# A change to a kernel

A Trainium2 kernel in raw Bass for eight cores. Each change is traced through the code before it is run; then its result is given, and at the end why.

## The inputs

From the reference program:

~~~python
D_MODEL = 1024
BATCH = 1
SEQ = 512
DEPTH = 1
NORM_EPS = 1e-6
RW_HEADS = 8
RW_HEAD_DIM = 64
RW_WIDTH = RW_HEADS * RW_HEAD_DIM
DECAY_LORA = 64
AAA_LORA = 64
GATE_LORA = 160
RW_GN_EPS = 64e-5
RW_SHIFT_WIDTH = 3 * RW_WIDTH + DECAY_LORA + AAA_LORA + GATE_LORA
MLA_HEADS = 8
QK_NOPE = 64
QK_ROPE = 32
V_DIM = 64
Q_LORA = 384
KV_LORA = 256
ROPE_BASE = 10000.0
Q_BLOCK = 128
ATTN_SCALE = 1.0 / math.sqrt(QK_NOPE + QK_ROPE)
IN_WIDTH = RW_SHIFT_WIDTH + Q_LORA + KV_LORA + QK_ROPE + 2 * D_MODEL
PEER_HEADS = 8
N_KEYS = 128
N_EXPERTS = N_KEYS * N_KEYS
PEER_TOPK = 16
D_QUERY = 256
TOKEN_BLOCK = 128
kernel_name = "hybrid_rwkv7_mla_peer_block"
~~~

The reference program's inputs, by name, type and shape, before any split over the cores:

~~~text
x: float32 [1, 512, 1024]
positions: int32 [1, 512]
norm1_w: float32 [1024]
w_in: float32 [1024, 4544]
rw_mu: float32 [1824]
rw_w0: float32 [512]
rw_w2: float32 [64, 512]
rw_a0: float32 [512]
rw_a2: float32 [64, 512]
rw_g2: float32 [160, 512]
rw_k_k: float32 [512]
rw_k_a: float32 [512]
rw_r_k: float32 [8, 64]
rw_ln_w: float32 [512]
rw_ln_b: float32 [512]
rw_w_o: float32 [512, 1024]
mla_q_norm_w: float32 [384]
mla_w_uq: float32 [384, 768]
mla_kv_norm_w: float32 [256]
mla_w_ukv: float32 [256, 1024]
mla_qn_nope_w: float32 [64]
mla_qn_pe_w: float32 [32]
mla_kn_nope_w: float32 [64]
mla_kn_pe_w: float32 [32]
mla_w_o: float32 [512, 1024]
w_out: float32 [1024, 1024]
norm2_w: float32 [1024]
peer_w_query: float32 [1024, 2048]
peer_sub_keys: float32 [8, 2, 128, 128]
peer_u: float32 [16384, 1024]
peer_v: float32 [16384, 1024]
~~~

## The kernel

This version passes the check below. Parts that the changes do not touch are left out, as marked.

~~~python
from contextlib import ExitStack
import numpy as np
import concourse.bass as bass
from concourse import mybir
F32 = mybir.dt.float32
F16 = mybir.dt.float16
I32 = mybir.dt.int32
U32 = mybir.dt.uint32
ALU = mybir.AluOpType
ACT = mybir.ActivationFunctionType
AX = mybir.AxisListType
NCORES = 8
P = 128
T = 512
# ... lines 15 to 18 left out
RT = RW // P
C = 64
NCH = T // C
NPR = NCH * RT
HALF = [slice(0, 64), slice(64, 128)]
GN_EPS = 64e-5
Q_LORA, KV_LORA, ROPE = 384, 256, 32
# ... lines 26 to 35 left out
OWN = slice(T - C, T)
# ... lines 37 to 51 left out
def constant_array():
# ... lines 53 to 61 left out
    half = ROPE // 2
# ... lines 63 to 82 left out
    def link(ins):
        n[0] += 1
        ins.then_inc(sem, 1)
        eng.wait_ge(sem, n[0])
    return link
def diagonal(bd, e):
    return bd[HALF[e], :, HALF[e]]
# ... lines 90 to 93 left out
def phase_trunk(nc, k, io):
    ps, own, small = k.ps, OWN, k.small
    fold, ident, ones, head_ones = map(k.const, ("fold_twice", "ident", "ones", "head_ones"))
    fold = fold[:, 0:C]
    head_of = head_ones[:, ::C]
    rope = slice(0, ROPE)
# ... lines 100 to 109 left out
    w2a2, narrow_w = k.view(26, [RW]), {"kpe": k.view(28, [KT, ROPE]), "gd1": k.view(31, [KT, ROPE])}
    raw_own, diff_own, sg, rk = k.view(30, [2, C + 2]), k.view(30 + 132 / 256, [C]), k.view(25, [2, C]), k.view(24, [RT, C])
    kp_own, keep = k.bonus, small[:, 96:100]
    key, v, kvd, kpe, qd = k.key, k.v, k.kvd, k.kpe, k.qd
# ... lines 114 to 117 left out
    bt, kt = k.view(162.25, [NPR, C]), k.view(178.25, [NPR, C])
    GR = 4
    GP = NPR // GR
    AakT, Kt = ([k.view(base + 2 * s, [GP, C]) for s in range(2)] for base in (64, 80))
    Vt = [k.view(88, [GP, C]), k.view(38, [GP, C])]
    ArkT, ArbT, Vt_last = k.view(20, [RT, C]), k.view(24, [RT, C]), k.view(50, [RT, C])
    KV, Bt, RV = k.view(90, [NPR, C]), k.view(114, [NPR, C]), k.view(130, [NPR, C])
    AabT, A_level = k.view(98, [NPR, C]), [k.view(kb, [NPR, C]) for kb in (8, 40, 106, 122, 154.25)]
    Tm, TmT, X = k.view(0, [NPR, C]), k.view(186.25, [NPR, C]), [k.view(138 + 2 * s, [GP, C]) for s in range(2)]
    ST, W, R, SA, tmp = *(k.view(52 + n, [RT, C]) for n in range(4)), k.view(44, [RT, C])
    K, V = k.view(162.25, [PAIRS, T]), k.view(170.25, [TT, HEADS * NOPE])
    down_sq, k_sq = k.view(122, [KVT, T]), [k.view(26, [T]), k.view(194.25, [T])]
    w_ukv, w_uqn, w_uqp = k.view(72, [KVT, 2 * HEADS * NOPE]), k.view(80, [QT, HEADS * NOPE]), k.view(86, [QT, HEADS * ROPE])
# ... lines 131 to 137 stand in the diff
    y_state, y, dev, dev_sq, yn, yg = (k.view(kb, [RT, C]) for kb in (53, 44, 54, 46, 47, 36))
    y_sum, y_mean, y_var, y_sd, y_rstd = (small[:, 100 + 4 * n:104 + 4 * n] for n in range(5))
    gates, mla_part, rwkv_part, mixed, mixedT = k.view(32, [2, T]), k.view(38, [T]), k.view(138, [T]), k.view(140, [T]), k.view(142, [RT, P])
    xo = k.view(16, [KT, C])
    w_gate = [k.view(kb, [2 * D]) for kb in (56, 178.25, 98, 8, 72, 80, 106, 122)]
# ... lines 143 to 146 left out
    tile_dst = {"wa": wa, "kpe": kpe, "gd0": sg[:, 0], "gd1": sg[:, 1]}
# ... lines 148 to 151 left out
    for j in range(KVT):
        tile_dst[f"kv{j}"] = kvd[:, j]
# ... lines 154 to 169 left out
    def level_mask(name, rows, n):
        m = k.const(name)[rows]
        return m.unsqueeze(1).to_broadcast([m.shape[0], n, C])
    def group(x, g):
        return x[:, g * GP:(g + 1) * GP]
    def bank(n, rows=slice(0, P), cols=GP * C):
        return ps[rows, n, 0:cols].rearrange("p (n t) -> p n t", t=C)
# ... lines 177 to 183 stand in the diff
    with nc.Block() as block:
        S = lambda names: map(k.sem, names.split())
        x_ld, w_ld, gate_ld, w_out_ld = ([k.sem(f"{name}{s}") for s in range(n)] for name, n in (
            ("x_ld", KT // 2), ("w_ld", NRAW), ("gate_ld", KT), ("w_out_ld", KT // 2)))
        small_ld, lora_ld, ukv_ld, up_ld, mask_ld, w_b_ld, w_a_ld = S(
# ... lines 189 to 201 left out
        kK_done, V_done, bB_done, RV_done, KV_done, own_pairs_done = S(
            "kK_done V_done bB_done RV_done KV_done own_pairs_done")
        ak_out, K_out, Vt_out, ab_out, B_out, RV_out, KV_out, ark_out = S(
            "ak_out K_out Vt_out ab_out B_out RV_out KV_out ark_out")
        level_ready, t_out, tt_out, x_done, x_out, t_done, vlast_out = S(
            "level_ready t_out tt_out x_done x_out t_done vlast_out")
# ... lines 208 to 213 left out
        mla_pe, MLA_PE = k.sem("mla_pe"), in_order("down_sums kv_columns kpe_columns kpe_swap q_up qpe_up q_sums qpe_sums qpe_swap")
        mla_act, MLA_ACT = k.sem("mla_act"), in_order("kvd_squares qd_squares kpe_squares kvd_sd kpe_sd qd_sd q_out qpe_out k_sd q_sd qpe_sd")
        mla_dve, MLA_DVE = k.sem("mla_dve"), in_order("down_inverse kvd0 kvd1 qd0 qd1 qd2 kpe_normed kpe k_inverse q qpe_normed qpe")
# ... lines 217 to 220 left out
        def _(sp):
# ... lines 222 to 225 left out
            sp.dma_start(pos[rope], io["positions"].to_broadcast([ROPE, T])).then_inc(small_ld, 16)
            for n, name in enumerate(streamed):
# ... lines 228 to 230 left out
                if n == NRAW - 1:
                    sp.dma_start(w2a2[0:64], io["rw_w2"]).then_inc(lora_ld, 16)
                    sp.dma_start(w2a2[64:128], io["rw_a2"]).then_inc(lora_ld, 16)
                    sp.dma_start(narrow_w["kpe"], io["w_kpe"]).then_inc(lora_ld, 16)
# ... lines 235 to 243 left out
            sp.wait_ge(KV_done, GR)
            sp.dma_start(w_uqn, io["w_uq_nope"]).then_inc(up_ld, 16)
            sp.wait_ge(RV_done, GR)
# ... lines 247 to 256 left out
            sp.wait_ge(mla_pe, MLA_PE["qpe_up"])
# ... lines 258 to 260 left out
            for b in range(2):
                sp.dma_start(k.norm2_rows[HALF[b]], io["norm2_rows"][b:b + 1].to_broadcast([C, T])).then_inc(mask_ld, 16)
# ... lines 263 to 278 left out
            def query_load(l):
                for half in range(2):
                    sp.dma_start(k.w_q[l][half], io["w_q"][l, half]).then_inc(k.w_q_ld[l], 16)
# ... lines 282 to 295 left out
        def _(pe):
            def project(n):
# ... lines 298 to 302 left out
                for f in range(KT):
# ... lines 304 to 306 left out
                    for w, xs in ((w_hi, x_hi), (w_hi, x_lo), (w_lo, x_hi)):
                        last = pe.matmul(ps[0:m, 1 + n % NB, 0:cols.stop - cols.start], w[:, n % NPART, f, 0:m], xs[:, f, cols],
                                         start=f == 0 and w is w_hi and xs is x_hi, stop=f == KT - 1 and w is w_lo)
                last.then_inc(tile_done, 1)
            def columns_of(rows_, out):
                return pe.matmul(out, rows_.to_broadcast([P, out.shape[0]]), ident, start=True, stop=True)
# ... lines 313 to 318 left out
            for t in range(TT):
                last = columns_of(small[:, t:t + 1], ps[:, 7, t * P:(t + 1) * P])
            last.then_inc(rstd_done, 1)
            def down_sums():
                pe.wait_ge(mla_act, MLA_ACT["kpe_squares"])
# ... lines 324 to 327 left out
                for t in range(TT):
                    pe.matmul(ps[:, 7, TT + t:TT + t + 1], kpe_sq[rope, t * P:(t + 1) * P], ones[rope, 0:1], start=True, stop=True)
                for f in range(QT):
                    last = pe.matmul(ps[:, 7, C:2 * C], ones, q_down_sq[:, f], start=f == 0, stop=f == QT - 1)
                last.then_inc(mla_pe, 1)
# ... lines 333 to 349 stand in the diff
                    pe.wait_ge(lora_ld, 96)
                    pe.wait_ge(tw_ready, 1)
                    for j in range(RT):
                        pe.matmul(ps[:, 4 + j], w2a2[0:64, j * P:(j + 1) * P], wa[0:64], start=True, stop=True).then_inc(z_done, 1)
                if name == "k2":
# ... lines 355 to 364 left out
                if name == "r3":
                    pe.wait_ge(inv_ready, 1)
                    for j in range(RT):
                        for t in range(TT):
                            at_ = 8 + (t * RT + j) * 2
                            for e in range(2):
                                last = columns_of(small[:, at_ + e:at_ + e + 1], ps[HALF[e], 4 + j, t * P:(t + 1) * P])
# ... lines 372 to 379 left out
            pe.wait_ge(rk_ready, RT)
            pe.wait_ge(out_ready, NT - 1)
            pe.matmul(ps[:, 2, 0:RT * C], head_ones, rk.rearrange("p j t -> p (j t)"), start=True, stop=True).then_inc(rk_done, 1)
            def products(bank_, stationary, moving, n, s_at, m_at):
                for q in range(n):
# ... lines 385 to 390 stand in the diff
            pe.wait_ge(at_ready, RT)
            pe.wait_ge(kt_ready, 1)
            pe.wait_ge(rt_own_ready, 1)
            pe.wait_ge(bt_ready, 1)
            products(5, kt, k.rt, RT, LAST * RT, 0).then_inc(own_pairs_done, 1)
            products(6, bt, k.rt, RT, LAST * RT, 0).then_inc(own_pairs_done, 1)
            down_sums()
            pe.wait_ge(g_out, 1)
            pe.wait_ge(out_ready, NT)
            for g in range(GR):
# ... lines 401 to 422 stand in the diff
                if g:
# ... lines 424 to 434 stand in the diff
                    pe.wait_ge(V_done, GR)
                    pe.wait_ge(Vt_out, GR)
                    pe.wait_ge(RV_out, GR)
                if j >= 2:
                    pe.wait_ge(k_out, j - 1)
                for f in range(KVT):
                    last = pe.matmul(ps[:, 4 + j % 2], w_ukv[:, f, j * P:(j + 1) * P], kvd[:, f], start=f == 0, stop=f == KVT - 1)
# ... lines 442 to 449 left out
            def q_up():
# ... lines 451 to 455 left out
                last.then_inc(mla_pe, 1)
            def qpe_up():
                pe.wait_ge(k_out, PAIRS - 1)
                for h in range(HEADS):
                    for f in range(QT):
                        last = pe.matmul(ps[rope, 4, h * C:(h + 1) * C], w_uqp[:, f, h * ROPE:(h + 1) * ROPE], qd[:, f], start=f == 0, stop=f == QT - 1)
                last.then_inc(mla_pe, 1)
            def q_sums():
                pe.wait_ge(mla_act, MLA_ACT["q_out"])
                pe.matmul(ps[:, 7, 0:RT * C], head_ones, qn_sq.rearrange("p j t -> p (j t)"), start=True, stop=True).then_inc(mla_pe, 1)
                pe.wait_ge(mla_act, MLA_ACT["qpe_out"])
                pe.wait_ge(k_out, PAIRS)
                pe.matmul(ps[rope, 5], k.const("pe_ones")[rope], qpe_sq[rope].rearrange("p h t -> p (h t)"), start=True, stop=True).then_inc(mla_pe, 1)
            def k_columns(j):
                if j == 0:
                    pe.wait_ge(mla_dve, MLA_DVE["k_inverse"])
                    pe.wait_ge(mla_act, MLA_ACT["qpe_out"])
                if j >= 2:
                    pe.wait_ge(k_ready, j - 1)
                for t in range(TT):
                    at_ = 48 + (j * TT + t) * 2
                    for e in range(2):
                        last = columns_of(small[:, at_ + e:at_ + e + 1], ps[HALF[e], 4 + 2 * (j % 2), t * P:(t + 1) * P])
                last.then_inc(k_inv_done, 1)
            def qpe_swap():
                pe.wait_ge(mla_dve, MLA_DVE["qpe_normed"])
                pe.wait_ge(mla_act, MLA_ACT["qpe_sd"])
                pe.matmul(ps[rope, 7], k.const("rope_swap")[rope], qpe[rope].rearrange("p h t -> p (h t)"), start=True, stop=True).then_inc(mla_pe, 1)
            def v_tile(t):
                if t == 0:
                    pe.wait_ge(ukv_ld, 16)
                    pe.wait_ge(mla_dve, MLA_DVE["qd2"])
                    pe.wait_ge(KV_out, GR)
                elif t == 1:
                    pe.wait_ge(mla_dve, MLA_DVE["kpe"])
                else:
                    pe.wait_ge(v_out, t - 1)
                for f in range(KVT):
                    last = pe.matmul(ps[:, 6 + t % 2], kvd[:, f, t * P:(t + 1) * P], w_ukv[:, f, HEADS * NOPE:], start=f == 0, stop=f == KVT - 1)
# ... lines 495 to 512 left out
            def first_product(n):
# ... lines 514 to 521 left out
                products(n % 2, A_level[level], Tm, GP, g * GP, g * GP).then_inc(x_done, 1)
            def second_product(m):
                g = m % GR
                pe.wait_ge(x_out, m + 1)
                pe.wait_ge(tt_out, m + 1)
                if m >= NX + 2:
                    pe.wait_ge(tt_out, GR + m - 1)
                elif m >= 2:
                    pe.wait_ge(t_out, GR + m - 1)
# ... lines 531 to 536 stand in the diff
                    last = products(2 + m % 2, X[m % 2], TmT, GP, 0, g * GP)
                last.then_inc(t_done, 1)
            for n in range(NX + GR + LAG):
                if n < NX + GR:
                    first_product(n)
# ... lines 542 to 544 left out
            def gate_piece(n):
                f, side = divmod(n, 2)
# ... lines 547 to 550 left out
                if n == 1:
                    pe.wait_ge(mla_dve, MLA_DVE["qpe"])
                for b in range(2):
                    at_ = side * D + b * T
                    last = pe.matmul(ps[HALF[b], 6 + side], xo[:, f], w_gate[f][:, at_:at_ + T], start=f == 0, stop=f == KT - 1)
                last.then_inc(gate_done, 1)
            def scores(j):
                if j == 0:
                    pe.wait_ge(mla_dve, MLA_DVE["q"])
                    pe.wait_ge(k_ready, PAIRS)
                    pe.wait_ge(mla_dve, MLA_DVE["kpe"])
                    pe.wait_ge(mla_dve, MLA_DVE["qpe"])
# ... lines 563 to 565 left out
                pe.matmul(ps[:, 4], qpe[rope, 2 * j:2 * j + 2].rearrange("p h t -> p (h t)"), kpe[rope], start=False, stop=True).then_inc(s_scored, 1)
# ... lines 567 to 587 left out
            for c in range(NCH):
# ... lines 589 to 591 left out
                if c:
                    pe.wait_ge(s_out, c)
                    products(0, at, ST, RT, c * RT, 0).then_inc(r_done, 1)
                    gate_piece(next(pieces))
                    pe.wait_ge(r_out, c)
                products(1, TmT, R if c else RV, RT, c * RT, 0).then_inc(sa_done, 1)
# ... lines 598 to 601 left out
                if c < LAST:
# ... lines 603 to 605 left out
                    products(2, Bt, SA, RT, c * RT, 0).then_inc(s_done, 1)
# ... lines 607 to 612 left out
            pe.wait_ge(vlast_out, 1)
# ... lines 614 to 620 left out
            products(2, ArbT, SA, RT, 0, 0).then_inc(tail_pe, 1)
# ... lines 622 to 638 left out
            for half, bank_ in ((0, 5), (1, 0)):
                pe.wait_ge(tail_dve, TAIL_DVE[f"mixed{half}"])
# ... lines 641 to 658 left out
        def _(act):
            def split_hi(n):
# ... lines 661 to 670 left out
                act.activation(w_hi[:, n % NPART, :, 0:tile_m(name)], tile_raw(name), ACT.Copy, scale=SCALE).then_inc(w_hi_ready, 1)
# ... lines 672 to 678 left out
            act.activation(small[:, 4:8], ps[:, 0, 0:TT], ACT.Sqrt, scale=1.0 / D, bias=k.eps[:, 0:1]).then_inc(rt_ready, 1)
            for n in range(1, NPART - 1):
                split_hi(n)
            for n in range(KT):
                act.wait_ge(xn_ready, n + 1)
                act.activation(x_hi[:, n], xn[:, n], ACT.Copy).then_inc(hi_ready, 1)
            def beside(name):
# ... lines 686 to 688 left out
                if name == "k1":
                    act.wait_ge(lo_ready, KT // 2)
                    act.wait_ge(lo_pool_ready, KT // 2)
                    for j in range(RT):
                        act.wait_ge(z_done, j + 1)
                        act.activation(lw[:, j], ps[:, 4 + j], ACT.Sigmoid, bias=k.vec("rw_w0", j)).then_inc(sw_ready, 1)
                if name == "k2":
                    for j in range(RT):
                        act.wait_ge(za_done, j + 1)
                        act.activation(a[:, j], ps[:, 4 + j], ACT.Sigmoid, bias=k.vec("rw_a0", j)).then_inc(a_ready, 1)
# ... lines 699 to 701 left out
                if name == "k3":
                    act.wait_ge(mix_done, S_AT["k3"] + 1)
                    for j in range(RT):
                        act.activation(kk2[:, j], key[:, j], ACT.Square, scale=k.vec("rw_k_k", j)).then_inc(kk2_ready, 1)
# ... lines 706 to 712 left out
                if name == "r2":
                    act.activation(ex[:, :], ex[:, :], ACT.Exp).then_inc(ex_ready, 1)
                    act.wait_ge(ss_ready, 1)
                    act.activation(small[:, 8:40], small[:, 8:40], ACT.Sqrt).then_inc(norm_ready, 1)
                if name == "r1":
                    act.wait_ge(g_done, 1)
                    act.activation(k.g[:, :, :], own_view(0), ACT.Copy).then_inc(g_out, 1)
                if name == "v1":
                    act.wait_ge(kt_ready, 1)
                    act.wait_ge(bt_ready, 1)
                    act.activation(down_sq[:, :], kvd[:, :], ACT.Square).then_inc(mla_act, 1)
                if name == "q2":
                    act.wait_ge(out_ready, T_AT["q2"] + 1)
                    act.activation(q_down_sq[:, :], qd[:, :], ACT.Square).then_inc(mla_act, 1)
                    act.activation(kpe_sq[rope], kpe[rope], ACT.Square).then_inc(mla_act, 1)
                if name == "r3":
                    act.wait_ge(ang_ready, 2)
                    for table in (k.sin, k.cos):
                        act.activation(table[rope], table[rope], ACT.Sin).then_inc(rope_ready, 1)
            for n, name in enumerate(TILES):
# ... lines 733 to 737 left out
                if name not in shifted:
                    act.activation(tile_dst[name][0:m], out[:, 1:C + 1] if is_own(name) else out, ACT.Copy, scale=1 / SCALE).then_inc(out_ready, 1)
                elif is_own(name):
                    act.activation(raw_own[0:m, raw_slot[name], 0:C + 1], out[:, 0:C + 1], ACT.Copy, scale=1 / SCALE).then_inc(out_ready, 1)
                else:
                    act.activation(raw[raw_slot[name]][:, 1:T + 1], out, ACT.Copy, scale=1 / SCALE).then_inc(out_ready, 1)
                beside(name)
            act.wait_ge(mla_pe, MLA_PE["down_sums"])
            act.activation(small[:, 40:44], ps[:, 7, 0:TT], ACT.Sqrt, scale=1.0 / KV_LORA, bias=k.eps[:, 0:1]).then_inc(mla_act, 1)
            act.activation(small[:, 44:48], ps[:, 7, TT:2 * TT], ACT.Sqrt, scale=1.0 / ROPE, bias=k.eps[:, 0:1]).then_inc(mla_act, 1)
            act.activation(q_down_rstd, ps[:, 7, C:2 * C], ACT.Sqrt, scale=1.0 / Q_LORA, bias=k.eps[:, 0:1]).then_inc(mla_act, 1)
            for g in range(GR):
# ... lines 750 to 756 stand in the diff
                        act.wait_ge(KV_done, g - 1)
                    if first_bank and g == 0:
                        act.wait_ge(decay_ready, 1)
                        act.wait_ge(rt_own_ready, 1)
                    for half in (1, 0):
                        if half == 0:
# ... lines 763 to 771 stand in the diff
                    act.activation(V[:, t], ps[:, 6 + t % 2], ACT.Copy).then_inc(v_out, 1)
                if n in (2, 3, 5, 6):
                    j = (2, 3, 5, 6).index(n)
                    act.wait_ge(k_done, j + 1)
                    if j >= 2:
                        act.wait_ge(k_ss_done, j - 1)
                    act.activation(K[:, j], ps[:, 4 + j % 2], ACT.Copy)
                    act.activation(k_sq[j % 2], ps[:, 4 + j % 2], ACT.Square).then_inc(k_out, 1)
                if n == 7:
                    act.wait_ge(mla_pe, MLA_PE["q_up"])
                    act.activation(qn_sq[:, :], own_view(7), ACT.Square)
                    act.activation(qn[:, :], own_view(7), ACT.Copy).then_inc(mla_act, 1)
                if n == 8:
                    act.wait_ge(mla_pe, MLA_PE["qpe_up"])
                    heads = ps[rope, 4].rearrange("p (h t) -> p h t", t=C)
                    act.activation(qpe_sq[rope], heads, ACT.Square)
                    act.activation(qpe[rope], heads, ACT.Copy).then_inc(mla_act, 1)
                if n == 9:
                    act.wait_ge(k_ss_done, PAIRS)
                    act.activation(small[:, 48:80], ps[:, 6, 0:2 * TT * PAIRS], ACT.Sqrt, scale=1.0 / NOPE, bias=k.eps[:, 0:1]).then_inc(mla_act, 1)
                if n == 11:
                    act.wait_ge(mla_pe, MLA_PE["q_sums"])
                    act.activation(qn_sd[:, :], own_view(7), ACT.Sqrt, scale=1.0 / NOPE, bias=k.eps[:, 0:1]).then_inc(mla_act, 1)
                    act.wait_ge(mla_pe, MLA_PE["qpe_sums"])
                    act.activation(qpe_sd[rope], ps[rope, 5].rearrange("p (h t) -> p h t", t=C), ACT.Sqrt, bias=k.eps[rope, 0:1]).then_inc(mla_act, 1)
            for n in range(NX + GR + LAG):
                if n < NX + GR:
# ... lines 799 to 801 left out
                    act.activation(X[n % 2], bank(n % 2), ACT.Copy).then_inc(x_out, 1)
# ... lines 803 to 809 left out
            def turned_out(j):
# ... lines 811 to 813 left out
                act.activation(probsT[:, j % 2], ps[:, 5].rearrange("p (t c) -> p t c", c=P), ACT.Copy).then_inc(pt_out, 1)
            def heads_out(j):
                act.wait_ge(o_done, j + 1)
                act.activation(oT[:, j], ps[:, 3, 0:C], ACT.Copy).then_inc(o_out, 1)
            act.wait_ge(v_done, TT)
            act.activation(small[:, 126:127], k.eps[:, 0:1], ACT.Exp)
# ... lines 820 to 829 left out
            act.activation(y_state[:, :], own_view(5), ACT.Copy).then_inc(tail_act, 1)
# ... lines 831 to 835 left out
            act.activation(mixedT[:, 2:4], ps[:, 0, 0:2 * P].rearrange("p (i c) -> p i c", c=P), ACT.Copy).then_inc(tail_act, 1)
        @block.vector
        def _(dve):
# ... lines 839 to 859 left out
            dve.reciprocal(small[:, 0:4], small[:, 4:8]).then_inc(rinv_ready, 1)
# ... lines 861 to 863 left out
            for n in range(KT):
                dve.scalar_tensor_tensor(xn[:, n], x[:, n], k.vec("norm1_w", n), ps[:, 7], ALU.mult, ALU.mult).then_inc(xn_ready, 1)
# ... lines 866 to 870 left out
            def beside(name):
# ... lines 872 to 880 left out
                if name == "k3":
# ... lines 882 to 884 left out
                    for j in range(RT):
                        dve.tensor_scalar(a_mod[:, j], a[:, j], k.vec("rw_k_a", j), keep[:, j:j + 1], ALU.mult, ALU.add).then_inc(am_ready, 1)
                if name == "r2":
# ... lines 888 to 890 left out
                    dve.tensor_scalar(small[:, 8:40], ps[:, 4, 0:2 * TT * RT], 1e-24, None, ALU.max).then_inc(ss_ready, 1)
                    dve.wait_ge(norm_ready, 1)
                    dve.reciprocal(small[:, 8:40], small[:, 8:40]).then_inc(inv_ready, 1)
                if name == "r3":
                    dve.wait_ge(ex_in, 1)
                    for j in range(RT):
                        dve.wait_ge(inv_done, j + 1)
                        dve.scalar_tensor_tensor(kk[:, j], key[:, j], k.vec("rw_k_k", j), ps[:, 4 + j], ALU.mult, ALU.mult).then_inc(kk_ready, 1)
# ... lines 899 to 905 left out
                if name == "v1":
                    dve.wait_ge(an_ready, 1)
                    dve.tensor_tensor(by_unit(bt), by_chunk(kk), by_chunk(a_neg), ALU.mult).then_inc(bt_ready, 1)
# ... lines 909 to 911 left out
                if name == "q0":
                    dve.wait_ge(kp_ready, 1)
                    dve.wait_ge(mix_done, S_AT["r3"] + 1)
                    for j in range(RT):
                        dve.scalar_tensor_tensor(rk[:, j], k.r[:, j], k.vec("rw_r_k", j), kp_own[:, j], ALU.mult, ALU.mult).then_inc(rk_ready, 1)
                    dve.tensor_tensor(k.rt[:, :, :], k.r[:, :, :], ea[:, :, own], ALU.mult).then_inc(rt_own_ready, 1)
            def token_shift(name):
                m, s, n = tile_m(name), raw_slot[name], C if is_own(name) else T
                side = raw_own[0:m, s] if is_own(name) else raw[s]
# ... lines 921 to 924 left out
                dve.tensor_tensor(by, side[:, 0:n], side[:, 1:n + 1], ALU.subtract).then_inc(diff_ready, 1)
                dve.wait_ge(diff_ready, S_AT[name] + 1)
                dve.scalar_tensor_tensor(tile_dst[name][0:m], by, k.vec(*tile_mu[name])[0:m], side[:, 1:n + 1], ALU.mult, ALU.add).then_inc(mix_done, 1)
# ... lines 928 to 936 left out
            for n, dst in enumerate((ArkT, ArbT)):
                dve.wait_ge(own_pairs_done, n + 1)
                dve.tensor_tensor(dst, bank(5 + n, cols=RT * C), level_mask("upto", slice(0, P), RT), ALU.mult).then_inc(ark_out, 1)
            dve.wait_ge(mla_act, MLA_ACT["kpe_sd"])
            dve.reciprocal(small[:, 40:48], small[:, 40:48]).then_inc(mla_dve, 1)
            for g in range(GR):
                dve.wait_ge(kK_done, g + 1)
                if g >= 2:
                    dve.wait_ge(RV_done, g - 1)
                for half in range(2):
                    if half:
                        dve.wait_ge(K_out, 2 * g + 1)
                    dve.tensor_tensor(half_group(AakT[g % 2], 0, half), unit_part(0, half, 1), level_mask("strict", slice(0, P), GP // 2), ALU.mult).then_inc(ak_out, 1)
                dve.wait_ge(bB_done, g + 1)
                for half in range(2):
                    if half:
                        dve.wait_ge(B_out, 2 * g + 1)
                    dve.tensor_tensor(half_group(AabT, g, half), unit_part(2, half, 1), level_mask("strict", slice(0, P), GP // 2), ALU.mult).then_inc(ab_out, 1)
                dve.wait_ge(ab_out, 2 * g + 2)
                link(dve.tensor_tensor(group(TmT, g), group(AabT, g), level_mask("level1_t", slice(0, P), GP), ALU.mult))
                dve.tensor_tensor(group(TmT, g), group(TmT, g), fold.unsqueeze(1).to_broadcast([P, GP, C]), ALU.add).then_inc(tt_out, 1)
# ... lines 958 to 979 stand in the diff
                if n == 9:
                    dve.wait_ge(mla_act, MLA_ACT["k_sd"])
                    dve.reciprocal(small[:, 48:80], small[:, 48:80]).then_inc(mla_dve, 1)
                if n in (12, 13, 15, 16):
                    j = (12, 13, 15, 16).index(n)
                    dve.wait_ge(k_inv_done, j + 1)
                    dve.scalar_tensor_tensor(K[:, j], K[:, j], k.vec("kn_nope_w"), ps[:, 4 + 2 * (j % 2)], ALU.mult, ALU.mult).then_inc(k_ready, 1)
                if n == 11:
                    dve.wait_ge(mla_act, MLA_ACT["q_sd"])
                    link(dve.reciprocal(qn_sd[:, :], qn_sd[:, :]))
                    dve.wait_ge(q_zero, 1)
                    for e in range(2):
                        last = dve.scalar_tensor_tensor(diagonal(q_bd, e), qn[HALF[e]], k.vec("qn_nope_w")[HALF[e]], qn_sd[HALF[e]], ALU.mult, ALU.mult)
                    last.then_inc(mla_dve, 1)
                if n in (14, 17):
                    own_heads = slice((n - 14) // 3 * HEADS // 2, ((n - 14) // 3 + 1) * HEADS // 2)
                    dve.wait_ge(mla_act, MLA_ACT["qpe_sd"])
                    link(dve.reciprocal(qpe_sd[rope, own_heads], qpe_sd[rope, own_heads]))
                if n == 17:
                    dve.scalar_tensor_tensor(qpe[rope], qpe[rope], k.vec("qn_pe_w")[rope], qpe_sd[rope], ALU.mult, ALU.mult).then_inc(mla_dve, 1)
                if n == 20:
                    own_of = lambda table: table[rope, own].unsqueeze(1).to_broadcast([ROPE, HEADS, C])
                    dve.wait_ge(mla_pe, MLA_PE["qpe_swap"])
                    link(dve.tensor_tensor(turned[rope], ps[rope, 7].rearrange("p (h t) -> p h t", t=C), own_of(k.sin), ALU.mult))
                    link(dve.tensor_tensor(qpe[rope], qpe[rope], own_of(k.cos), ALU.mult))
                    dve.tensor_tensor(qpe[rope], qpe[rope], turned[rope], ALU.add).then_inc(mla_dve, 1)
            for n in range(NX + GR + LAG):
# ... lines 1007 to 1010 left out
                if 0 <= m < NX:
                    dve.tensor_tensor(group(Tm, g), bank(2 + m % 2), group(Tm, g), ALU.add).then_inc(t_out, 1)
                    dve.wait_ge(t_out, GR + m + 1)
                    dve.transpose(group(TmT, g).rearrange("p n t -> p (n t)"), group(Tm, g).rearrange("p n t -> p (n t)")).then_inc(tt_out, 1)
                if m >= NX:
                    dve.tensor_tensor(group(TmT, g), bank(2 + m % 2), group(TmT, g), ALU.add).then_inc(tt_out, 1)
# ... lines 1017 to 1024 left out
            def bottom(j):
# ... lines 1026 to 1029 left out
                dve.tensor_scalar(diag[:, j % 2], ident, ri[:, j:j + 1], None, ALU.mult).then_inc(diag_ready, 1)
            for c in range(NCH):
                now = slice(c * RT, (c + 1) * RT)
                if c:
                    dve.wait_ge(r_done, c)
                    dve.tensor_tensor(R, bank(0, cols=RT * C), RV[:, now], ALU.add).then_inc(r_out, 1)
# ... lines 1036 to 1040 left out
                dve.tensor_copy(SA, bank(1, cols=RT * C)).then_inc(sa_out, 1)
# ... lines 1042 to 1050 left out
                if c < LAST - 1:
                    dve.wait_ge(s_out, c + 1)
                    dve.tensor_tensor(W, ST, KV[:, (c + 1) * RT:(c + 2) * RT], ALU.add).then_inc(w_add, 1)
# ... lines 1054 to 1095 left out
        def _(pool):
# ... lines 1097 to 1104 left out
            for t, (table, quarter) in enumerate(((k.sin, 0.0), (k.cos, 0.25))):
# ... lines 1106 to 1115 left out
                pool.tensor_scalar(table[rope], table[rope], float(np.float32(3.1415925)), -float(np.float32(3.1415925)), ALU.min, ALU.max).then_inc(ang_ready, 1)
# ... lines 1117 to 1129 left out
            pool.tensor_tensor(by_unit(kt), by_chunk(key), by_chunk(k_neg), ALU.mult).then_inc(kt_ready, 1)
# ... lines 1131 to 1133 left out
            pool.wait_ge(mla_pe, MLA_PE["down_sums"])
            for g in range(GR):
                pool.wait_ge(ab_out, 2 * g + 2)
                for level, dst in zip(LEVELS[1:], A_level):
                    pool.tensor_tensor(group(dst, g), group(AabT, g), level_mask(f"level{level}_t", slice(0, P), GP), ALU.mult).then_inc(level_ready, 1)
            pool.wait_ge(RV_done, GR)
            pool.memset(q_bd[:, :], 0.0).then_inc(q_zero, 1)
            pool.wait_ge(q_zero, 1)
def phase_peer(nc, k, io):
# ... lines 1143 to 1159 left out
    ps = k.ps
    fold = k.const("fold_twice")[:, 0:C]
    iota = k.const("iota").unsqueeze(1).to_broadcast([P, TOPK, TOPK])
    with nc.Block() as block:
# ... lines 1164 to 1177 left out
        def _(pe):
            ident, fold_twice = k.const("ident"), k.const("fold_twice")
# ... lines 1180 to 1198 left out
            def scores(l):
# ... lines 1200 to 1202 left out
                for i in range(4):
                    half, side = divmod(i, 2)
                    last = pe.matmul(ps[HALF[half], 3 + l % 2, side * NK:(side + 1) * NK], qT[:, l % 2, i], k.subk[:, 4 * l + i], start=True, stop=True)
                last.then_inc(sc_done, 1)
            for half, bank in ((0, 0), (1, 4)):
                pe.wait_ge(hw_ready, half + 1)
# ... lines 1209 to 1242 left out
        def _(act):
# ... lines 1244 to 1247 left out
            act.activation(hwT[:, 2:4], ps[:, 4, 0:2 * P].rearrange("p (i c) -> p i c", c=P), ACT.Copy).then_inc(hT_out[1], 1)
            act.wait_ge(rstd_ready, 1)
            act.activation(hn, hw, ACT.Copy, scale=rstd).then_inc(hn_ready, 1)
# ... lines 1251 to 1376 left out
def laid_out(inputs):
    get = lambda n: np.asarray(inputs[n])
    half = ROPE // 2
# ... lines 1380 to 1401 left out
    for group, start, tiles in (("r", 0, RT), ("k", RW, RT), ("v", 2 * RW, RT), ("q", q_at, QT), ("kv", kv_at, KVT)):
# ... lines 1403 to 1427 left out
def build(nc, io):
    with ExitStack() as ctx:
# ... lines 1430 to 1433 left out
        k.small = ctx.enter_context(nc.sbuf_tensor("small", [P, P], F32))
        k.eps = ctx.enter_context(nc.sbuf_tensor("eps", [P, 2], F32))
        k.chunk_decay = ctx.enter_context(nc.sbuf_tensor("chunk_decay", [P, RT, NCH], F32))
        k.ps = ctx.enter_context(nc.psum_tensor("ps", [P, 8, 512], F32))
        def view(at_kb, shape, dtype=F32):
            words = int(np.prod(shape)) * mybir.dt.size(dtype) // 4
            at = int(at_kb * 256)
            a = arena[:, at:at + words]
            if dtype != F32:
                a = a.bitcast(dtype)
            if len(shape) > 1:
                names = "abcd"[:len(shape)]
                a = a.rearrange(f"p ({' '.join(names)}) -> p {' '.join(names)}", **dict(zip(names[1:], shape[1:])))
            return a
        k.view = view
# ... lines 1449 to 1452 left out
        k.kvd, k.kpe, k.key, k.v = view(32, [KVT, T]), view(36, [T]), view(40, [RT, T]), view(48, [RT, T])
        k.sin, k.cos = view(196.25, [T]), view(198.25, [T])
# ... lines 1455 to 1462 left out
        k.vec = lambda name, n=0: k.vecs[:, VEC_AT[name] + n:VEC_AT[name] + n + 1]
        k.const = lambda name: k.consts[:, CONST_AT[name][0]:sum(CONST_AT[name])]
# ... lines 1465 to 1485 left out
~~~

## The check

Each version is built for the chip and then run in the instruction-level simulator with its race detector on. The run must end, and the outputs must be finite and agree with the reference within bounds. A version can fail by a data race, a semaphore race, a deadlock, NaN or inf, wrong values, a read of memory that it has not written, or a refusal by the build. The simulator fills memory that was never written with NaN and refuses most reads of bytes that still belong to an earlier tile. The race detector takes semaphore waits and drains, with what follows from them, as order. Queue order serves between TensorE's matmuls and transposes, except in the row-tile case below; on another engine it does not order a compute instruction's write after an earlier compute instruction's read, whatever the distance. It also counts as data races, when nothing orders them, two engines on one PSUM bank and 32-partition quadrant, reads included; two matmuls from different row tiles of one tiling mode into one bank and quadrant; and two Pool instructions in which different Q7 cores both read or both write the same 16 partitions, the cores being counted from each operand's start partition. A wait on an engine's compute instruction covers its earlier compute instructions. Most reads of SBUF or PSUM bytes last written under another tensor's name are refused, padding included.

## Change 1, to the kernel above

~~~diff
--- before.py
+++ after.py
@@ -131,7 +131,7 @@
     qn, qn_sq, qn_sd, q_bd, qpe = (k.view(64 + kb, shape) for kb, shape in ((0, [PAIRS, C]), (1, [PAIRS, C]), (2, [PAIRS, C]), (3, [PAIRS, P]), (5, [HEADS, C])))
     q_down_sq, q_down_rstd = k.view(128, [QT, C]), k.view(25.5, [C])
     qpe_sq, qpe_sd, turned = (k.view(kb, [HEADS, C]) for kb in (142, 88, 48))
-    kpe_sq, kpe_turned = k.view(126, [T]), k.view(48, [T])
+    kpe_sq, kpe_turned = k.view(126, [T]), k.view(144, [T])
     probs, probsT, diag = k.view(138, [2, T]), k.view(142, [2, TT, P]), k.view(45, [2, P])
     mask, oT = k.view(40, [T]), k.view(51, [RT, C])
     mx, nb, rs, ri = (small[:, 80 + 4 * n:84 + 4 * n] for n in range(4))
@@ -177,7 +177,13 @@
     def unit_part(first_bank, half, part_):
         return ps[:, first_bank + half].rearrange("p (n x t) -> p n x t", x=2, t=C)[:, :, part_]
     def half_group(x, g, half):
-        return x[:, g * GP + half * (GP // 2):g * GP + (half + 1) * (GP // 2)]
+        return x[:, g * GP + half:(g + 1) * GP:2]
+    def two_banks(n):
+        return ps[:, n:n + 2, 0:GP // 2 * C].rearrange("p b (i t) -> p b i t", t=C)
+    def by_parity(x):
+        return x.rearrange("p (i b) t -> p b i t", b=2)
+    def crossed(q, e):
+        return (q + e) % 2
     def own_view(n, at_=0):
         return ps[:, n, at_:at_ + RT * C].rearrange("p (j t) -> p j t", t=C)
     NX, LAG = (len(LEVELS) - 2) * GR, 2
@@ -333,17 +339,17 @@
             def kv_columns():
                 pe.wait_ge(mla_dve, MLA_DVE["down_inverse"])
                 for t in range(TT):
-                    last = columns_of(small[:, 40 + t:41 + t], ps[:, 7, t * P:(t + 1) * P])
+                    last = columns_of(small[:, 40 + t:41 + t], ps[:, 2, t * P:(t + 1) * P])
                 last.then_inc(mla_pe, 1)
             def kpe_columns():
                 pe.wait_ge(mla_dve, MLA_DVE["kvd1"])
                 for t in range(TT):
-                    last = columns_of(small[:, 44 + t:45 + t], ps[rope, 7, t * P:(t + 1) * P])
+                    last = columns_of(small[:, 44 + t:45 + t], ps[rope, 2, t * P:(t + 1) * P])
                 last.then_inc(mla_pe, 1)
             def kpe_swap():
                 pe.wait_ge(mla_dve, MLA_DVE["kpe_normed"])
                 pe.wait_ge(mla_act, MLA_ACT["qd_sd"])
-                pe.matmul(ps[rope, 7], k.const("rope_swap")[rope], kpe[rope], start=True, stop=True).then_inc(mla_pe, 1)
+                pe.matmul(ps[rope, 2], k.const("rope_swap")[rope], kpe[rope], start=True, stop=True).then_inc(mla_pe, 1)
             for n, name in enumerate(TILES):
                 project(n)
                 if name == "k1":
@@ -385,6 +391,12 @@
                     for e in range(2):
                         last = pe.matmul(ps[HALF[e], bank_, q * C:(q + 1) * C], stationary[HALF[e], s_at + q], moving[HALF[e], m_at + q], start=True, stop=True)
                 return last
+            def crossed_products(bank_, stationary, moving):
+                for q in range(GP):
+                    for e in range(2):
+                        o = crossed(q, e)
+                        last = pe.matmul(ps[HALF[e], bank_ + q % 2, q // 2 * C:(q // 2 + 1) * C], stationary[HALF[o], q], moving[HALF[o], q], start=True, stop=True)
+                return last
             def fold_and(n):
                 fold_word, step = int(FOLD_KB * 256), int((AT_KB - FOLD_KB) * 256) + n * C
                 return k.arena[:, fold_word:fold_word + 2 * step].rearrange("p (s x) -> p s x", s=2)[:, :, 0:C]
@@ -401,22 +413,27 @@
                 for side, first_bank, done_ in ((kt, 0, kK_done), (None, 4, V_done), (bt, 2, bB_done)):
                     if side is None:
                         if g:
-                            pe.wait_ge(Vt_out, g)
+                            pe.wait_ge(KV_out, g)
                         else:
                             pe.wait_ge(mix_done, len(shifted))
+                            pe.wait_ge(mla_act, MLA_ACT["qd_sd"])
+                            pe.wait_ge(ark_out, 2)
                         for q in range(GP):
                             chunk, j = divmod(g * GP + q, RT)
                             for e in range(2):
-                                last = pe.matmul(ps[HALF[e], 4, q * C:(q + 1) * C], v[HALF[e], j, chunk * C:(chunk + 1) * C], ident[HALF[e], HALF[e]], start=True, stop=True)
+                                last = pe.matmul(ps[HALF[crossed(q, e)], 6 + q % 2, q // 2 * C:(q // 2 + 1) * C], v[HALF[e], j, chunk * C:(chunk + 1) * C], ident[HALF[e], HALF[e]], start=True, stop=True)
                     else:
                         if g:
                             pe.wait_ge(ak_out if side is kt else ab_out, 2 * g)
                             pe.wait_ge(K_out if side is kt else B_out, 2 * g)
+                            if side is bt:
+                                pe.wait_ge(mla_dve, MLA_DVE[("kvd1", "kpe_normed", "kpe")[g - 1]])
                         elif side is bt:
                             pe.wait_ge(ark_out, 1)
                         for q in range(GP):
                             for e in range(2):
-                                last = pe.matmul(ps[HALF[e], first_bank + q // 4, q % 4 * P:(q % 4 + 1) * P], side[HALF[e], g * GP + q], fold_and(g * GP + q)[HALF[e]], start=True, stop=True)
+                                o = crossed(q, e) if side is kt else e
+                                last = pe.matmul(ps[HALF[o], first_bank + q % 2, q // 2 * P:(q // 2 + 1) * P], side[HALF[e], g * GP + q], fold_and(g * GP + q)[HALF[e]], start=True, stop=True)
                     last.then_inc(done_, 1)
                 pe.wait_ge(ak_out, 2 * g + 2)
                 pe.wait_ge(Vt_out, g + 1)
@@ -424,11 +441,11 @@
                     pe.wait_ge(RV_out, g)
                 else:
                     pe.wait_ge(ark_out, 2)
-                products(5, AakT[g % 2], Vt[g % 2], GP, 0, 0).then_inc(RV_done, 1)
+                crossed_products(4, AakT[g % 2], Vt[g % 2]).then_inc(RV_done, 1)
                 pe.wait_ge(K_out, 2 * g + 2)
-                if g:
-                    pe.wait_ge(KV_out, g)
-                products(6, Kt[g % 2], Vt[g % 2], GP, 0, 0).then_inc(KV_done, 1)
+                crossed_products(6, Kt[g % 2], Vt[g % 2]).then_inc(KV_done, 1)
+                pe.wait_ge(ab_out, 2 * g + 2)
+                pe.wait_ge(B_out, 2 * g + 2)
                 (kv_columns, kpe_columns, kpe_swap, lambda: None)[g]()
             def k_pair(j):
                 if j == 0:
@@ -531,6 +548,7 @@
                 else:
                     pe.wait_ge(ab_out, 2 * GR)
                     pe.wait_ge(B_out, 2 * GR)
+                    pe.wait_ge(mla_dve, MLA_DVE["kpe"])
                 if m < NX:
                     last = products(2 + m % 2, TmT, X[m % 2], GP, g * GP, 0)
                 else:
@@ -750,7 +768,7 @@
                 act.wait_ge(V_done, g + 1)
                 if g >= 2:
                     act.wait_ge(KV_done, g - 1)
-                act.activation(Vt[g % 2], bank(4), ACT.Copy).then_inc(Vt_out, 1)
+                act.activation(by_parity(Vt[g % 2]), two_banks(6), ACT.Copy).then_inc(Vt_out, 1)
                 for first_bank, dst, at_, done_, theirs, ours in ((0, Kt[g % 2], 0, kK_done, ak_out, K_out), (2, Bt, g, bB_done, ab_out, B_out)):
                     act.wait_ge(done_, g + 1)
                     if first_bank == 0 and g >= 2:
@@ -763,9 +781,11 @@
                             act.wait_ge(theirs, 2 * g + 1)
                         act.activation(half_group(dst, at_, half), unit_part(first_bank, half, 0), ACT.Copy).then_inc(ours, 1)
                 act.wait_ge(KV_done, g + 1)
-                act.activation(group(KV, g), bank(6), ACT.Copy).then_inc(KV_out, 1)
+                act.activation(by_parity(group(KV, g)), two_banks(6), ACT.Copy).then_inc(KV_out, 1)
                 if g == GR - 1:
-                    act.activation(Vt_last[:, :], Vt[g % 2][:, GP - RT:], ACT.Copy).then_inc(vlast_out, 1)
+                    act.activation(Vt_last[:, ::2], Vt[g % 2][:, GP - RT::2], ACT.Copy)
+                    act.activation(Vt_last[HALF[0], 1::2], Vt[g % 2][HALF[1], GP - RT + 1::2], ACT.Copy)
+                    act.activation(Vt_last[HALF[1], 1::2], Vt[g % 2][HALF[0], GP - RT + 1::2], ACT.Copy).then_inc(vlast_out, 1)
             def beside_inverse(n):
                 for t in {1: (0, 1), 3: (2,), 4: (3,)}.get(n, ()):
                     act.wait_ge(v_done, t + 1)
@@ -958,22 +978,22 @@
                 dve.wait_ge(tt_out, g + 1)
                 dve.transpose(group(Tm, g).rearrange("p n t -> p (n t)"), group(TmT, g).rearrange("p n t -> p (n t)")).then_inc(t_out, 1)
                 dve.wait_ge(RV_done, g + 1)
-                dve.tensor_copy(group(RV, g), bank(5)).then_inc(RV_out, 1)
+                dve.tensor_copy(by_parity(group(RV, g)), two_banks(4)).then_inc(RV_out, 1)
                 if g == 0:
                     dve.wait_ge(mla_act, MLA_ACT["qd_sd"])
                     link(dve.reciprocal(q_down_rstd, q_down_rstd))
                     dve.wait_ge(mla_pe, MLA_PE["kv_columns"])
                     for f in range(KVT):
-                        dve.scalar_tensor_tensor(kvd[:, f], kvd[:, f], k.vec("mla_kv_norm_w", f), ps[:, 7], ALU.mult, ALU.mult).then_inc(mla_dve, 1)
+                        dve.scalar_tensor_tensor(kvd[:, f], kvd[:, f], k.vec("mla_kv_norm_w", f), ps[:, 2], ALU.mult, ALU.mult).then_inc(mla_dve, 1)
                     for f in range(QT):
                         dve.scalar_tensor_tensor(qd[:, f], qd[:, f], k.vec("mla_q_norm_w", f), q_down_rstd, ALU.mult, ALU.mult).then_inc(mla_dve, 1)
                 if g == 1:
                     dve.wait_ge(mla_pe, MLA_PE["kpe_columns"])
-                    dve.scalar_tensor_tensor(kpe[rope], kpe[rope], k.vec("kn_pe_w")[rope], ps[rope, 7], ALU.mult, ALU.mult).then_inc(mla_dve, 1)
-                if g == GR - 1:
+                    dve.scalar_tensor_tensor(kpe[rope], kpe[rope], k.vec("kn_pe_w")[rope], ps[rope, 2], ALU.mult, ALU.mult).then_inc(mla_dve, 1)
+                if g == GR - 2:
                     dve.wait_ge(mla_pe, MLA_PE["kpe_swap"])
                     dve.wait_ge(rope_ready, 2)
-                    link(dve.tensor_tensor(kpe_turned[rope], ps[rope, 7], k.sin[rope], ALU.mult))
+                    link(dve.tensor_tensor(kpe_turned[rope], ps[rope, 2], k.sin[rope], ALU.mult))
                     link(dve.tensor_tensor(kpe[rope], kpe[rope], k.cos[rope], ALU.mult))
                     dve.tensor_tensor(kpe[rope], kpe[rope], kpe_turned[rope], ALU.add).then_inc(mla_dve, 1)
             def beside_inverse(n):
~~~

### Trace

1. Hunks in order.
 - `kpe_turned` moves from 48 to 144 KB (2 KB).
 - `half_group` becomes a stride-2 slice. `two_banks`, `by_parity` and `crossed` are new.
 - `kv_columns`, `kpe_columns` and `kpe_swap` move from bank 7 to bank 2.
 - `crossed_products` is new.
 - V goes to banks 6/7 with new waits, kK and bB pick the bank by `q % 2`, and kK is crossed.
 - RV goes to banks 4/5 and KV to 6/7. Waits on `ab_out` and `B_out` precede the MLA helpers.
 - `second_product` waits for `kpe`.
 - ACT copies Vt and KV from two banks, and `Vt_last` takes three copies.
 - DVE copies RV from two banks, reads bank 2, and does the kpe rotation at g = 2.

2. Sizes: RT = 4, GP = 8, GR = 4, so g runs 0..3 and q runs 0..7. Does the new PSUM layout match its readers? Unit q lies in bank `first_bank + q % 2`, columns `q // 2 * P`. `unit_part(b, half, part_)` gives four entries i of bank half. `half_group` gives elements g*8+half, +2, +4, +6, which is q = 2i+half. For g = 3, half = 1 the slice is 25:32:2, giving 25, 27, 29, 31: four entries, as `GP // 2` in the mask expects. For 64-column blocks `two_banks` is [128, 2, 4, 64] with b = q%2 and i = q//2. `by_parity` splits `(i b)` with b = 2, again q = 2i+b. Shapes and order agree for AakT, AabT, Kt, Bt, Vt, KV and RV.

3. Do the crossed halves return to place? For q = 0, `crossed` is e; for q = 1 it is 1-e. kK reads rows `HALF[e]` and writes `HALF[o]`, so head e of odd q sits in the other half of AakT and Kt. V writes `HALF[crossed(q, e)]`, the same half. `crossed_products` reads both operands at `HALF[o]` and writes `HALF[e]`. RV and KV therefore end uncrossed. The stationary and moving operands share partitions in every call. bB keeps `o = e`, so Bt and AabT are uncrossed, as the later `products` calls need.

4. Do two row tiles meet in one bank and quadrant? In banks 0, 4 and 6 (even q) row half e writes half e. In banks 1, 5 and 7 (odd q) row half e writes half 1-e. V and KV share banks 6/7 with the same mapping. A mapping change within one tiling mode needs a completed wait or an explicit drain; each change below has a wait:
 - Bank 5 held the own pairs (e to e), and RV at g = 0 follows `pe.wait_ge(ark_out, 2)`, whose DVE reads came after those matmuls.
 - Bank 1 goes back to e-to-e in `first_product`. PE has by then passed `ak_out` 8 and `K_out` 8, both of which imply kK finished.
 - Bank 7 held `down_sums`, and V follows the `qd_sd` wait.
 Each quadrant sees one row tile between waits.

5. Cross-engine use of banks 6/7. V at g = 0 waits for `qd_sd` (last ACT read of the bank 7 sums) and `ark_out` 2 (DVE read of bank 6). ACT copies Vt after `V_done` g+1, and PE waits for `Vt_out` g+1 before RV, hence before KV. ACT copies KV after `KV_done` g+1, and V at g = 1, 2, 3 waits for `KV_out` g = 1, 2, 3. `v_tile(0)` waits for `KV_out` 4, which covers both banks.

6. Banks 4/5. RV at g = 0 waits for `ark_out` 2. Bank 4's last printed reader is the DVE `kk` product, earlier on DVE than the `bt_ready` increment that PE has awaited. Later RVs wait for `RV_out` g. `k_pair(0)` keeps `RV_out` 4, which now guards bank 4 as well as 5. No gap shows.

7. Bank 2 is shared by bB and the MLA helpers. After g's bB, PE waits for `ab_out` 2g+2 and `B_out` 2g+2, so DVE and ACT have left banks 2/3 before the helper writes. DVE then reads bank 2. `MLA_DVE` counts are kvd1 = 3, kpe_normed = 7, kpe = 8. bB at g = 1, 2, 3 waits for 3, 7, 8. DVE reaches 3 (and then 6) in g = 0, 7 in g = 1 and 8 in g = 2. The ACT reads of bank 2 in g+1 follow that bB. `second_product(0)` also waits for `kpe`. Closed.

8. Is there a cycle? g = 0: PE ends on `ab_out` 2 and `B_out` 2. DVE gives the first `ab_out` after `bB_done` 1, and ACT and DVE swap banks through `ab_out` 1 and `B_out` 1. Neither needs `kv_columns` first. DVE then takes `RV_done` 1, already issued, and `kv_columns`. g = 1: kK needs only counts from g = 0; V needs `KV_out` 1, and ACT reaches it after `KV_done` 1, which PE issues before its final g = 0 waits. bB needs `mla_dve` 3, which needs only `kv_columns` from g = 0. g = 2: bB needs 7, whose `kpe_columns` was issued at the end of g = 1. g = 3: bB needs 8, needing `kpe_swap` of g = 2 and `rope_ready` 2, given by ACT beside r3. No cycle. Semaphore targets stay single-producer and ordered.

9. Vt reuse: ACT at g = 2 overwrites Vt[0] after `KV_done` 1, with RV_0 earlier on PE. Kt keeps the same kind of wait, and AakT keeps `RV_done` g-1. All still cover the crossed reads.

10. `Vt_last`: g = 3, q = 4..7 map to slots 0..3. `[:, ::2]` from `[:, 4::2]` copies q 4 and 6 straight. Slots 1 and 3 come from q 5 and 7 with halves exchanged by the last two copies. ACT's own Vt write is ordered before the reads through `Vt_out` 4, RV/KV on PE and `KV_done` 4. The destination at 50 KB overlays v, whose last reads precede `KV_done` 4. The increment on the third copy covers the earlier two. The last two copies are 64 partitions starting at 0 and 64, a half-to-half move between distinct operands. Closed.

11. `kpe_turned` at 144..146 KB, written by DVE at g = 2. At the old 48 KB it would have overlapped v, still read for V at g = 3, so the move matters. Printed neighbours: X ends at 142, `qpe_sq` at 144 and RV at 138; A_level[4] starts at 154.25. `probsT` (142..146) is written after `scores`, which wait for `kpe`. `AT_KB`, `FOLD_KB` and the early views of lines 114 to 117 are left out, so overlap with them cannot be checked. The producer and reader of `kpe_turned` are linked on DVE.

12. Operand legality. The two-bank reads by ACT and DVE have at most three free dims; the Trainium skill (Advanced Engine Details and Errata) says one instruction may read multiple PSUM banks. A matmul from row half 1 to output half 0 is a tile position (64, 0), which the skill's TensorE page describes through independent row and column groups. Everything written to PSUM is fp32.

13. Weighing: the layout algebra, the bank waits and the counts close. The riskiest new access is bB of g+1 into bank 2 while DVE reads the MLA columns there, closed by `pe.wait_ge(mla_dve, MLA_DVE[("kvd1", "kpe_normed", "kpe")[g - 1]])`. The residue of doubt is the unseen occupant of 144..146 KB. The forecast is a pass.

Verdict before the run: it passes the check (chance of passing: 84 in 100).

### Result

The version passed the check. It also gave the right result on a Trainium2 chip.

## Why change 1 passed

A near version failed with a data race:

~~~text
PsumBankConflict: PSUM bank conflict (core 0): PE WRITE(ps) and the earlier DVE READ(ps) both use PSUM bank 6, partitions 0-31, and nothing orders them: the earlier instruction is DVE instruction #110 and engine PE is only synchronized with DVE instructions through #107.
Prior Instruction I-3182 : DVE TensorTensor wait:S[trunk_own_pairs_done]>=2 out=[dt.float32@arena_set+6144:[[51328, 128], [1, 256]]] in=[dt.float32@ps_set+3072:[[4096, 128], [1, 256]], dt.float32@consts_set+1040:[[1616, 128], [0, 4], [1, 64]]] op=AluOpType.mult  update:S[trunk_ark_out]++1
[cut]
~~~

From that version to this one:

~~~diff
--- before.py
+++ after.py
@@ -132,5 +132,5 @@
     q_down_sq, q_down_rstd = k.view(128, [QT, C]), k.view(25.5, [C])
     qpe_sq, qpe_sd, turned = (k.view(kb, [HEADS, C]) for kb in (142, 88, 48))
-    kpe_sq, kpe_turned = k.view(126, [T]), k.view(48, [T])
+    kpe_sq, kpe_turned = k.view(126, [T]), k.view(144, [T])
     probs, probsT, diag = k.view(138, [2, T]), k.view(142, [2, TT, P]), k.view(45, [2, P])
     mask, oT = k.view(40, [T]), k.view(51, [RT, C])
@@ -418,4 +418,5 @@
                             pe.wait_ge(mix_done, len(shifted))
                             pe.wait_ge(mla_act, MLA_ACT["qd_sd"])
+                            pe.wait_ge(ark_out, 2)
                         for q in range(GP):
                             chunk, j = divmod(g * GP + q, RT)
@@ -427,5 +428,5 @@
                             pe.wait_ge(K_out if side is kt else B_out, 2 * g)
                             if side is bt:
-                                pe.wait_ge(mla_dve, MLA_DVE[("kvd1", "kpe_normed", "kpe_normed")[g - 1]])
+                                pe.wait_ge(mla_dve, MLA_DVE[("kvd1", "kpe_normed", "kpe")[g - 1]])
                         elif side is bt:
                             pe.wait_ge(ark_out, 1)
@@ -990,5 +991,5 @@
                     dve.wait_ge(mla_pe, MLA_PE["kpe_columns"])
                     dve.scalar_tensor_tensor(kpe[rope], kpe[rope], k.vec("kn_pe_w")[rope], ps[rope, 2], ALU.mult, ALU.mult).then_inc(mla_dve, 1)
-                if g == GR - 1:
+                if g == GR - 2:
                     dve.wait_ge(mla_pe, MLA_PE["kpe_swap"])
                     dve.wait_ge(rope_ready, 2)
~~~

The easiest place to break is the first V product. The kernel before the change put it in bank 4; the change puts it in `6 + q % 2`. Bank 6 then still holds the second own-pair product, written by `products(6, bt, k.rt, ...)` and read by DVE through `bank(5 + n, cols=RT * C)` at n = 1. That read increments `ark_out` to 2.

Before the change, the next writer of bank 6 was KV at g = 0, behind RV's `pe.wait_ge(ark_out, 2)`. V now comes earlier, so it carries its own `pe.wait_ge(ark_out, 2)`.

The near version lacked that line. Its V waits were `mix_done` and `qd_sd`, and neither covers this read. The other three hunks do not touch this pair. They belong to a second fault, found by reading and not by this message: in the near version bB at g = 3 waited only for `kpe_normed` and overwrote the `kpe_swap` result in bank 2, which DVE read only later, after `bB_done` 4. The rotation therefore moves to g = 2, bB at g = 3 waits for `kpe`, and `kpe_turned` leaves 48 KB, where v is still read at g = 3. The message names it: DVE #110, I-3182, input at `ps_set+3072`, which is 6 * 512, with `update:S[trunk_ark_out]++1`. PE was ordered with DVE only through #107. The PE instruction is not named; it is likely the first V matmul of g = 0, the first printed PE write to bank 6 after the own pairs.

The deciding rule is in the check and on the skill's PSUM page: two engines on one bank and quadrant need an order, reads included. The page measured such collisions on trn2 with wrong data. The near version on a chip: not run.

The trace in hindsight. The forecast was right. Step 5 decided it: "V at g = 0 waits for `qd_sd` (last ACT read of the bank 7 sums) and `ark_out` 2 (DVE read of bank 6)", exactly the pair the near version left open. Step 13 ranked the later bB write to bank 2 as riskier; this message concerns bank 6, though by the code the near version was also wrong in bank 2 at g = 3. Recounted: kvd1 = 3, kpe_normed = 7, kpe = 8; the slice 25:32:2 gives 25, 27, 29, 31. Steps 6 and 11 rested partly on left-out lines. The pass settles for the simulator the open doubt about who occupies 144 to 146 KB; the correct chip result agrees.

To carry over. When a product moves to another PSUM bank and so becomes that bank's next writer, find the bank's last reader on another engine and check that a wait covering that read stands before the moved write, not only before the later product that used to come first.
